# A change to a kernel

A Trainium2 kernel in raw Bass. Each change is traced through the code before it is run; then its result is given, and at the end why.

## The inputs

From the reference program:

~~~python
D_MODEL = 1024
BATCH = 1
SEQ = 1024
DEPTH = 1
DEC_BATCH = 8
DEC_SEQ = 16
PAST_LEN = 1024
CHUNK = 64
D_RNN = 1024
N_LRU_BLOCKS = 16
LRU_BLOCK = D_RNN // N_LRU_BLOCKS
CONV_W = 4
LRU_C = 8.0
SB_HEADS = 4
SB_HEAD_DIM = 128
SB_WIDTH = SB_HEADS * SB_HEAD_DIM
Q_BLOCK = 128
KEY_BLOCK = 128
ML_HEADS = 4
ML_QK_DIM = 64
ML_V_DIM = 128
ML_QK_WIDTH = ML_HEADS * ML_QK_DIM
ML_V_WIDTH = ML_HEADS * ML_V_DIM
N_BRANCH = 3
N_EXPERTS = 32
TOP_K = 4
D_FF = 512
SWIGLU_LIMIT = 7.0
SWIGLU_ALPHA = 1.702
MAX_GROUP_BLOCK = 1024
D_PLE = 256
DN_ALPHA = (2 * DEPTH) ** 0.25
DN_BETA = (8 * DEPTH) ** -0.25
LN_EPS = 1e-5
IN_WIDTHS = (D_RNN, D_RNN, SB_WIDTH, SB_WIDTH, SB_WIDTH, ML_QK_WIDTH, ML_QK_WIDTH,
             ML_V_WIDTH, ML_V_WIDTH, ML_HEADS, ML_HEADS, N_BRANCH * D_MODEL)
N_IN = sum(IN_WIDTHS)
F_GATE_OFF = sum(IN_WIDTHS[:10])
F32 = jnp.float32
kernel_name = 'hybrid_streaming_encoder_step'
~~~

The reference program's inputs, by name, type and shape:

~~~text
x_prompt: float32 [1, 1024, 1024]
x_sample: float32 [8, 16, 1024]
cache_sb_k: float32 [1, 8, 1024, 4, 128]
cache_sb_v: float32 [1, 8, 1024, 4, 128]
state_conv: float32 [1, 8, 3, 1024]
state_lru: float32 [1, 8, 1024]
state_mlstm_c: float32 [1, 8, 4, 64, 128]
state_mlstm_n: float32 [1, 8, 4, 64]
state_mlstm_m: float32 [1, 8, 4]
p_prompt: float32 [1, 1, 1024, 256]
p_sample: float32 [1, 8, 16, 256]
w_in: float32 [1, 1024, 8200]
b_in: float32 [1, 8200]
conv_w: float32 [1, 4, 1024]
conv_b: float32 [1, 1024]
lru_wr: float32 [1, 16, 64, 64]
lru_br: float32 [1, 1024]
lru_wi: float32 [1, 16, 64, 64]
lru_bi: float32 [1, 1024]
lru_lambda: float32 [1, 1024]
ml_norm_g: float32 [1, 512]
w_pa: float32 [1, 1024, 1024]
w_pb: float32 [1, 512, 1024]
w_pc: float32 [1, 512, 1024]
w_out: float32 [1, 1024, 1024]
ln1_g: float32 [1, 1024]
ln1_b: float32 [1, 1024]
router_w: float32 [1, 1024, 32]
router_b: float32 [1, 32]
exp_w1: float32 [1, 32, 1024, 1024]
exp_b1: float32 [1, 32, 1024]
exp_w2: float32 [1, 32, 512, 1024]
exp_b2: float32 [1, 32, 1024]
ple_w: float32 [1, 256, 1024]
ple_gate_w: float32 [1, 1024, 1024]
ple_gate_b: float32 [1, 1024]
ln2_g: float32 [1, 1024]
ln2_b: float32 [1, 1024]
~~~

## The kernel

This version passes the check below. Parts that the changes do not touch are left out, as marked.

~~~python
from contextlib import ExitStack, contextmanager
import numpy as np
import concourse.bass as bass
from concourse import mybir
F32 = mybir.dt.float32
I32 = mybir.dt.int32
U32 = mybir.dt.uint32
F32R = mybir.dt.float32r
ALU = mybir.AluOpType
ACT = mybir.ActivationFunctionType
AX_X = mybir.AxisListType.X
P = 128
D = 1024
DT = D // P
TP = 1024
NB, LS = 8, 16
TS = NB * LS
T = TP + TS
NT = T // P
# ... lines 20 to 28 left out
NE, TOPK, FF = 32, 4, 512
FT = FF // P
# ... lines 31 to 39 left out
SLOTS = 192
NSLOT = T * TOPK + NE * SLOTS
MAXBLK = NSLOT // SLOTS
# ... lines 43 to 48 left out
    def sem(name):
        owned.append(nc.alloc_semaphore(name))
        return owned[-1]
# ... lines 52 to 64 left out
        lo = ctx.enter_context(nc.sbuf_tensor("w_stream_low", [P, self.WR * 512], F32R, side="right"))
        self.raw, self.hi, self.lo = (t[:].rearrange("p (s n) -> p s n", n=512) for t in (raw, hi, lo))
        self.a_raw, self.a_hi, self.a_lo = (t[:, 0:3 * DT * P].rearrange("p (s k c) -> p s k c", s=3, k=DT)
                                            for t in (raw, hi, lo))
        sem = ctx.enter_context(stage_semaphores(nc))
# ... lines 70 to 118 left out
def stage_front(nc, g, x_hi, x_lo, stream):
    with ExitStack() as ctx:
        sem = ctx.enter_context(stage_semaphores(nc))
        x = ctx.enter_context(nc.sbuf_tensor("x_tokens", [P, NT, D], F32))
        rows = ctx.enter_context(nc.sbuf_tensor("vector_rows", [P, P], F32))
# ... lines 124 to 136 left out
        turned = sem("x_turned")
# ... lines 138 to 153 left out
        def part(t, n):
# ... lines 155 to 159 left out
        def _(sp):
            xp = g.x_prompt[0].rearrange("(i p) d -> i p d", p=P)
            for i in range(NT):
                sp.dma_start(x[:, i, :], xp[i] if i < NT - 1 else g.x_sample.rearrange("b t d -> (b t) d")
                             ).then_inc(x_in[i], 16)
                if i == 2:
                    for dst, src in loads:
                        sp.dma_start(dst, src).then_inc(rows_in, 16)
# ... lines 168 to 172 left out
        def _(pool):
            pool.memset(g.ident[:], 0.0).then_inc(filled, 1)
            pool.wait_ge(filled, 1)
            pool.affine_select(out=g.ident[:], in_=g.ident[:], compare_op=ALU.not_equal, fill=1.0,
                               base=0, pattern=[[-1, P]], channel_multiplier=1).then_inc(ident_ready, 1)
# ... lines 178 to 185 left out
            pool.affine_select(out=g.tri_neg[:], in_=g.tri_neg[:], compare_op=ALU.is_ge, fill=0.0,
                               base=0, pattern=[[-1, P]], channel_multiplier=1)
            pool.affine_select(out=g.tri_before[:], in_=g.tri_before[:], compare_op=ALU.is_ge, fill=0.0,
                               base=-1, pattern=[[1, P]], channel_multiplier=-1)
            pool.affine_select(out=g.strict[:], in_=g.strict[:], compare_op=ALU.is_ge, fill=0.0,
                               base=-1, pattern=[[1, P]], channel_multiplier=-1)
            pool.affine_select(out=g.strict_s[:], in_=g.strict_s[:], compare_op=ALU.is_ge, fill=0.0,
                               base=-1, pattern=[[1, P]], channel_multiplier=-1).then_inc(masks, 1)
            pool.affine_select(out=g.causal[:], in_=g.causal[:], compare_op=ALU.is_ge, fill=NEG,
                               base=0, pattern=[[1, P]], channel_multiplier=-1)
            pool.affine_select(out=g.causal_s[:], in_=g.causal_s[:], compare_op=ALU.is_ge, fill=NEG,
                               base=0, pattern=[[1, P]], channel_multiplier=-1).then_inc(masks, 1)
            pool.affine_select(out=g.sel[:], in_=g.sel[:], compare_op=ALU.not_equal, fill=1.0,
                               base=0, pattern=[[-1, H], [0, P]], channel_multiplier=1)
            pool.wait_ge(masks, 2)
            for tile, fill in ((g.strict_s, 0.0), (g.causal_s, NEG)):
                view = tile[:].rearrange("s (b t) -> s b t", t=LS)
                pool.affine_select(out=view, in_=view, compare_op=ALU.is_ge, fill=fill, base=0,
                                   pattern=[[-LS, NB], [0, LS]], channel_multiplier=1)
        @block.tensor
        def _(pe):
            pe.wait_ge(ident_ready, 1)
            for n, (i, q) in enumerate(units):
# ... lines 209 to 214 left out
                last.then_inc(turned, 1)
                if n == 9:
                    pe.wait_ge(rows_in, 16 * len(loads))
                    nc.tensor.transpose(g.bank[6][:, 0:P], rows[:], g.ident[:]).then_inc(row_turned, 1)
# ... lines 219 to 223 left out
        def _(act):
            for n in range(len(units)):
                act.wait_ge(turned, n + 1)
                nc.scalar.copy(part(x_hi, n), bank(n)).then_inc(high, 1)
# ... lines 228 to 260 left out
def stage_lru(nc, g, x_hi, x_lo, stream):
    order = [("x", 0)] + [piece for m in range(DT) for piece in (("x", m + 1), ("g", m)) if piece[1] < DT]
    at = {piece: n for n, piece in enumerate(order)}
    with ExitStack() as ctx:
        sem = ctx.enter_context(stage_semaphores(nc))
        def sb(name, shape, dt=F32):
            return ctx.enter_context(nc.sbuf_tensor(name, shape, dt))
# ... lines 268 to 406 left out
        def _(act):
# ... lines 408 to 420 left out
            def gate_tanh(m):
                for c, (lo, hi) in enumerate(CHUNKS3):
# ... lines 423 to 427 left out
                    for half in range(2):
                        rows, src = slice(64 * half, 64 * half + 64), slice(64 - 64 * half, 128 - 64 * half)
# ... lines 430 to 553 left out
def stage_ml_project(nc, g, x_hi, x_lo, turn, m, stream):
    NBK, R = 6, 3
# ... lines 556 to 558 left out
    with ExitStack() as ctx:
        sem = ctx.enter_context(stage_semaphores(nc))
        def sb(name, shape, dt=F32):
            return ctx.enter_context(nc.sbuf_tensor(name, shape, dt))
# ... lines 563 to 572 left out
        spare = k_tok[0:H].rearrange("h i d -> h (i d)")
# ... lines 574 to 601 left out
        turned = sem("g_turned")
# ... lines 603 to 683 left out
        def _(pe):
# ... lines 685 to 704 left out
            def turn_gates():
# ... lines 706 to 711 left out
                last.then_inc(turned, 1)
# ... lines 713 to 715 left out
                last.then_inc(turned, 1)
# ... lines 717 to 771 left out
        def _(dve):
# ... lines 773 to 825 left out
            dve.wait_ge(turned, 2)
# ... lines 827 to 847 left out
        def _(act):
            def gate_rows(q):
                act.wait_ge(gate_prod, q + 1)
                for c, (lo, hi) in enumerate(GATE_PARTS[q]):
                    for a, row in enumerate((ig, fg)):
                        part = 32 * a
# ... lines 854 to 905 left out
        sem = ctx.enter_context(stage_semaphores(nc))
        def sb(name, shape, dt=F32):
            return ctx.enter_context(nc.sbuf_tensor(name, shape, dt))
# ... lines 909 to 1039 left out
        sem = ctx.enter_context(stage_semaphores(nc))
# ... lines 1041 to 1043 left out
        p, half, par = self.units[u]
# ... lines 1045 to 1054 left out
def stage_sb_prompt(nc, g, qT, kT, v_tok, cache):
    units = [(h, qb) for h in range(H) for qb in (4, 3, 5, 2, 6, 1, 7, 0)]
    N, LAG, R, WR = len(units), 3, 4, 4
    groups = [(n, lo, min(lo + 4, qb + 1)) for n, (h, qb) in enumerate(units) for lo in range(0, qb + 1, 4)]
    group_of = [[i for i, (m, lo, hi) in enumerate(groups) if m == n] for n in range(N)]
    with ExitStack() as ctx:
        sem = ctx.enter_context(stage_semaphores(nc))
        def sb(name, shape):
            return ctx.enter_context(nc.sbuf_tensor(name, shape, F32))
# ... lines 1064 to 1145 left out
        def _(pool):
            for n, (h, qb) in enumerate(units):
                pool.wait_ge(sig_ready, n + 1)
                for tile, fill in ((stay, 1.0), (w, 0.0)):
                    part = tile[:, n % R, qb * P:(qb + 1) * P]
                    last = pool.affine_select(out=part, in_=part, compare_op=ALU.is_ge, fill=fill, base=-1,
                                              pattern=[[-1, P]], channel_multiplier=1)
                last.then_inc(masked, 1)
        @block.vector
        def _(dve):
            one = g.ones[:, 0:1]
            def scan(n):
                keys = (units[n][1] + 1) * P
                part = stay[:, n % R, 0:keys][:, ::-1]
# ... lines 1160 to 1174 left out
def stage_sb_sample(nc, g, qT, k_new, v_new, cache):
# ... lines 1176 to 1178 left out
    F, U, KR, VR = len(phases), len(units), cache.KR, cache.VR
    HW = HALF * P
    with ExitStack() as ctx:
        sem = ctx.enter_context(stage_semaphores(nc))
        def sb(name, shape):
            return ctx.enter_context(nc.sbuf_tensor(name, shape, F32))
# ... lines 1185 to 1233 left out
        def _(pool):
# ... lines 1235 to 1241 left out
            pool.affine_select(out=seg[:], in_=seg[:], compare_op=ALU.is_ge, fill=0.0, base=0,
                               pattern=[[-LS, NB]], channel_multiplier=1).then_inc(zeroed, 1)
            pool.wait_ge(zeroed, 3)
            pool.affine_select(out=seg[:], in_=seg[:], compare_op=ALU.is_ge, fill=0.0, base=LS - 1,
                               pattern=[[LS, NB]], channel_multiplier=-1).then_inc(seg_ready, 1)
            pool.memset(y_rows[:], 0.0).then_inc(zeroed, 1)
        @block.tensor
        def _(pe):
# ... lines 1250 to 1314 left out
            nc.tensor.transpose(g.bank[6][:, 0:P], g.strict_s[:], g.ident[:]).then_inc(mask_turned, 1)
# ... lines 1316 to 1386 left out
        def _(dve):
            one = g.ones[:, 0:1]
            def scan(f):
                p, half = phases[f]
                lo, hi = half * HW, (half + 1) * HW
                part = stay[:, p % 2, lo:hi][:, ::-1]
# ... lines 1393 to 1421 left out
            def new_left():
# ... lines 1423 to 1432 left out
                for p in range(G):
                    part = stay_new[:, p, ::-1]
# ... lines 1435 to 1462 left out
def stage_mlstm(nc, g, m, ycT, load_ahead):
    U, S_IN, E_M, G_W = range(4)
    A = HD + 1
    with ExitStack() as ctx:
        sem = ctx.enter_context(stage_semaphores(nc))
        def sb(name, shape):
            return ctx.enter_context(nc.sbuf_tensor(name, shape, F32))
# ... lines 1470 to 1558 left out
        def _(pool):
# ... lines 1560 to 1563 left out
            pool.affine_select(out=seg[:], in_=seg[:], compare_op=ALU.is_ge, fill=0.0, base=0,
                               pattern=[[-LS, NB]], channel_multiplier=1).then_inc(filled, 1)
            pool.wait_ge(filled, 3)
            pool.affine_select(out=seg[:], in_=seg[:], compare_op=ALU.is_ge, fill=0.0, base=LS - 1,
                               pattern=[[LS, NB]], channel_multiplier=-1).then_inc(filled, 1)
# ... lines 1569 to 1701 left out
        def _(dve):
# ... lines 1703 to 1767 left out
            for i in range(NT):
                for h in range(H):
                    part = hc[:, i, h * P:(h + 1) * P]
# ... lines 1771 to 1775 left out
        def sb(name, shape):
            return ctx.enter_context(nc.sbuf_tensor(name, shape, F32))
# ... lines 1778 to 1783 left out
        self.src = ((g.w_pa, DT, 0), (g.w_pb, H, 0), (g.w_pc, H, H))
# ... lines 1785 to 1793 left out
        for half in range(2):
# ... lines 1795 to 1811 left out
        half, k = divmod(n, DT)
        sp.dma_start(self.w[:, n % self.WR, :], self.source[:, k, half * 512:(half + 1) * 512]
                     ).then_inc(self.w_in[n % self.WR], 16)
def stage_mix(nc, g, mixT, yb, yc, early, out_early):
# ... lines 1816 to 1822 stand in the diff
            return ctx.enter_context(nc.sbuf_tensor(name, shape, dt))
        x_hi = sb("xT_chunk_high", [P, DT, CHUNK3], F32R)
# ... lines 1825 to 1832 left out
        sig = sb("gate_sigmoid", [P, RING, CHUNK3])
# ... lines 1834 to 1849 left out
        Y_PARTS = {0: (0, yb, 0), 1: (H, yc, 0), DT: (0, xa, 0), 2 * DT: (H, xa, H)}
# ... lines 1851 to 1870 left out
        def _(pe):
            for n, (c, r, m) in enumerate(units):
                if n >= NSET:
                    pe.wait_ge(mul_ready, n - NSET + 1)
# ... lines 1875 to 1895 left out
        def _(act):
# ... lines 1897 to 1903 left out
            def y_high_part(n):
                c = n // U
                to, src, first = Y_PARTS[n % U]
# ... lines 1907 to 1909 left out
                for k in range(H):
                    nc.scalar.copy(y_hi[:, to + k, :], src[:, first + k, cols]).then_inc(y_high, 1)
# ... lines 1912 to 1921 left out
            for n, (c, r, m) in enumerate(units):
# ... lines 1923 to 1930 left out
                if n >= RING:
                    act.wait_ge(mul_ready, n - RING + 1)
                    if adds(n - RING + 1):
                        act.wait_ge(add_ready, adds(n - RING + 1))
# ... lines 1935 to 1939 left out
        def _(dve):
# ... lines 1941 to 1945 left out
            def y_low_part(n):
                c = n // U
                to, src, first = Y_PARTS[n % U]
# ... lines 1949 to 1988 left out
def stage_out(nc, g, mixT, x1T, early, load_ahead):
    R, WR = 3, OutInputs.WR
    w, w_in = early.w, early.w_in
    pieces = [(half, k) for half in range(2) for k in range(DT)]
    with ExitStack() as ctx:
        sem = ctx.enter_context(stage_semaphores(nc))
        def sb(name, shape, dt=F32):
            return ctx.enter_context(nc.sbuf_tensor(name, shape, dt))
# ... lines 1997 to 2023 left out
        turned = sem("o_turned")
# ... lines 2025 to 2029 left out
        def _(sp):
# ... lines 2031 to 2034 left out
            for i in range(NT):
                if i >= R:
                    sp.wait_ge(x1_out[i % R], 16 * (i // R))
                    sp.wait_ge(turned, 2 * (i - R + 1))
                src = xp[i] if i < NT - 1 else g.x_sample.rearrange("b t d -> (b t) d")
                sp.dma_start(x[:, i % R, :], src).then_inc(x_in[i % R], 16)
                if i == 0:
                    for a, v in enumerate((g.ln1_g, g.ln1_b)):
                        sp.dma_start(norm[:, a, :], v.broadcast_to([P, D])).then_inc(norm_in, 16)
# ... lines 2044 to 2046 left out
        def _(pe):
            def turn(i):
# ... lines 2049 to 2052 left out
                for half in range(2):
# ... lines 2054 to 2059 left out
                    last.then_inc(turned, 1)
# ... lines 2061 to 2079 left out
        def _(dve):
# ... lines 2081 to 2094 left out
            for i in range(NT):
                s = i % R
                dve.wait_ge(x_in[s], 16 * (i // R + 1))
                for half in range(2):
                    n = 2 * i + half
                    part = x[:, s, half * 512:(half + 1) * 512]
# ... lines 2101 to 2122 left out
        def _(act):
            def move(i):
                for half in range(2):
                    n = 2 * i + half
                    act.wait_ge(turned, n + 1)
# ... lines 2128 to 2170 left out
        def sb(name, shape):
            return ctx.enter_context(nc.sbuf_tensor(name, shape, F32))
# ... lines 2173 to 2179 left out
        half, k = n // PIECES, n % PIECES
# ... lines 2181 to 2184 left out
        rows = self.g.p_prompt[0, 0, i * P:(i + 1) * P, :] if i < NT - 1 else self.g.p_sample[0].rearrange(
            "b t d -> (b t) d")
# ... lines 2187 to 2194 left out
def stage_route(nc, g, x1T, early):
    R = 3
    rw, rb, wr, p_tok, rw_in, w_in, p_in = (early.rw, early.rb, early.wr, early.p_tok, early.rw_in, early.w_in,
                                            early.p_in)
    with ExitStack() as ctx:
        sem = ctx.enter_context(stage_semaphores(nc))
        def sb(name, shape, dt=F32):
            return ctx.enter_context(nc.sbuf_tensor(name, shape, dt))
        cmp = sb("block_compare", [P, MAXBLK, NE])
# ... lines 2204 to 2218 left out
        before = sb("picked_before_tile", [P, NT + 1, NE])
        blocks = sb("blocks", [P, 4, NE])
        gsum = sb("gate_sum", [P, NT, 1])
        dest_f = sb("dest_f", [P, NT * TOPK])
        bid = sb("block_ids", [P, MAXBLK])
        ctl_f = sb("control_f", [P, 1 + MAXBLK])
        code = sb("pick_tokens_gates", [P, NT, TOPK, 2], I32)
        dest = sb("pick_slots", [P, NT * TOPK], I32)
        fill = sb("unused_slots", [P, NSLOT // 64, 2], I32)
# ... lines 2228 to 2231 left out
        bg = sb("ple_gate_bias", [P, D])
        pT_hi = sb("pT_high", [P, 2, T], F32R)
        pT_lo = sb("pT_low", [P, 2, T], F32R)
# ... lines 2235 to 2240 stand in the diff
        x_high = sem("t_x_high")
        x_split = sem("t_x_split")
# ... lines 2243 to 2269 left out
        scattered = sem("t_scattered")
# ... lines 2271 to 2281 left out
        def _(sp):
# ... lines 2283 to 2286 left out
                sp.dma_start(x1[:, n % R, :], g.x1_d[i * P:(i + 1) * P, half * 512:(half + 1) * 512]
                             ).then_inc(x1_in[n % R], 16)
# ... lines 2289 to 2294 stand in the diff
            sp.dma_start(g.table_d.rearrange("(p c) o -> p (c o)", p=64), fill[0:64].rearrange("p c o -> p (c o)")
                         ).then_inc(fill_out, 16)
# ... lines 2297 to 2299 left out
            for i in range(3, NT):
                sp.wait_ge(p_turned, (i - 3) // 2 + 1)
# ... lines 2302 to 2307 stand in the diff
            pool.wait_ge(b2_clear, 1)
            pool.memset(b2_p[:].bitcast(F32), 0.0).then_inc(b2_clear, 1)
# ... lines 2310 to 2312 left out
            pool.memset(fill[:, :, 1], 0).then_inc(ids_ready, 1)
            pool.iota(code[:, :, :, 0], pattern=[[P, NT], [0, TOPK]], base=0, channel_multiplier=1)
# ... lines 2315 to 2320 stand in the diff
            pool.wait_ge(gates_kept, 1)
            pool.wait_ge(w_split, 2 * PIECES)
            for i in range(NT):
                for k in range(TOPK):
                    c = i * TOPK + k
                    pool.indirect_dma_start(
                        out=g.table_d, out_offset=bass.IndirectOffsetOnAxis(ap=dest[:, c:c + 1], axis=0),
                        in_=code[:, i, k, :], in_offset=None).then_inc(scattered, 16)
            pool.wait_ge(scattered, 16 * NT * TOPK)
        @block.tensor
        def _(pe):
# ... lines 2332 to 2354 left out
            for i in range(NT):
# ... lines 2356 to 2358 left out
                for k in range(2):
                    last = nc.tensor.transpose(g.bank[6 + i // 2 % 2][:, (k * 2 + i % 2) * P:(k * 2 + i % 2 + 1) * P],
                                               p_tok[:, i % 3, k * P:(k + 1) * P], g.ident[:])
                if i % 2 or i == NT - 1:
                    last.then_inc(p_turned, 1)
                if i == 3:
                    pe.wait_ge(logit_moved, 3)
                    for j in range(NT):
# ... lines 2367 to 2372 stand in the diff
                    pe.wait_ge(mul_ready, n - 1)
                gate, proj = g.bank[2 + 2 * (n % 2)], g.bank[3 + 2 * (n % 2)]
                for k in range(PIECES):
# ... lines 2376 to 2379 left out
                    else:
                        if k == DT and half == 0:
                            pe.wait_ge(p_moved, i // 2 + 1)
                        hi, lo = (part[:, k - DT, i * P:(i + 1) * P] for part in (pT_hi, pT_lo))
# ... lines 2384 to 2388 left out
                        last.then_inc(w_free, 1)
# ... lines 2390 to 2395 stand in the diff
                                     start=True, stop=True).then_inc(rank_prod, 1)
                    turn_gates()
# ... lines 2398 to 2403 stand in the diff
                i, half = units[n]
# ... lines 2405 to 2443 left out
            for n, (i, half) in enumerate(units):
# ... lines 2445 to 2454 left out
                if n == 0:
                    for half in range(2):
# ... lines 2457 to 2459 left out
                        act.dma_start(g.residual_d[T + P:T + SLOTS, cols],
                                      pT_hi[0:SLOTS - P, half, 0:512].bitcast(F32)).then_inc(pad_out, 16)
# ... lines 2462 to 2465 left out
        def _(dve):
# ... lines 2467 to 2487 left out
            def add_residual(n):
# ... lines 2489 to 2498 left out
                part = x1[:, n % R, :]
# ... lines 2500 to 2541 left out
            nblk, upto, base, one = (blocks[:, a, :] for a in range(4))
            def count_blocks():
# ... lines 2544 to 2557 left out
                link(nc.vector.tensor_tensor(base, upto, nblk, ALU.subtract))
                link(nc.vector.tensor_scalar(base, base, float(SLOTS), None, ALU.mult))
            def place():
                link(nc.vector.tensor_tensor(rank[:], rank[:], base.unsqueeze(1).broadcast_to([P, NT, NE]), ALU.add))
                for k in range(TOPK):
# ... lines 2563 to 2566 left out
            def set_control():
                link(nc.vector.tensor_tensor(cmp[:], upto.unsqueeze(1).broadcast_to([P, MAXBLK, NE]),
                                             bid[:].unsqueeze(2).broadcast_to([P, MAXBLK, NE]), ALU.is_le))
                link(nc.vector.tensor_reduce(ctl_f[:, 1:], cmp[:], AX_X, ALU.add))
                link(nc.vector.tensor_scalar(ctl_f[:, 1:], ctl_f[:, 1:], float(NE - 1), None, ALU.min))
                link(nc.vector.tensor_scalar(bid[:, 0::2], bid[:, 0::2], upto[:, NE - 1:NE], None, ALU.is_lt))
# ... lines 2573 to 2578 stand in the diff
            rows_low(1)
            for c in range(5):
                n = min(2, NT - 2 * c)
                part = slice(2 * c * P, (2 * c + n) * P)
                dve.wait_ge(p_high, c + 1)
# ... lines 2584 to 2589 stand in the diff
                if n + 2 < len(units):
                    rows_low(n + 2)
# ... lines 2592 to 2596 left out
                    count_blocks()
                if n == 4:
# ... lines 2599 to 2604 stand in the diff
    HF = FF // 2
    GLU_LIMIT = float(np.float32(7.0 / (1.0 + np.exp(-1.702 * 7.0))))
    OUTS = ((6, 1, 0), (7, 1, 1), (4, 0, 0), (5, 0, 1))
    with ExitStack() as ctx:
        sem = ctx.enter_context(stage_semaphores(nc))
        def sb(name, shape, dt=F32):
            return ctx.enter_context(nc.sbuf_tensor(name, shape, dt))
        w1 = sb("expert_w1", [P, 2, DT, 2, HF])
        w2 = sb("expert_w2", [P, FT, D])
        w1_lo = sb("expert_w1_low", [P, 2, DT, 2, HF], F32R)
# ... lines 2615 to 2627 stand in the diff
        xgT = sb("slot_rowsT", [P, 2, DT, 2, SLOTS], F32R)
        hid = sb("gate_and_up", [P, 2, 2, SLOTS])
        low = sb("low_part_and_bias", [P, 2, 2, SLOTS])
        act_t = sb("expert_act", [P, 2, SLOTS])
        act_p = sb("expert_act_parts", [P, FT, 2 * SLOTS], F32R)
# ... lines 2633 to 2656 stand in the diff
        t_high = sem("e_t_high")
        t_moved = sem("e_t_moved")
# ... lines 2659 to 2687 left out
        def expert_of(eng, n):
            return eng.value_load(g.ctl[0:1, bass.ds(n + 1, 1)], min_val=0, max_val=NE - 1)
# ... lines 2690 to 2692 left out
        def _(sp):
            def load_w1(e, pair):
                src = g.exp_w1[0][bass.ds(e, 1)].rearrange("o (k p) n -> p (o k) n", p=P)
                for part in range(2):
                    lo = part * FF + pair * HF
                    sp.dma_start(w1[:, pair, :, part, :], src[:, :, lo:lo + HF]).then_inc(w1_in[pair], 16)
# ... lines 2699 to 2711 stand in the diff
            e = expert_of(sp, 1)
            sp.wait_ge(w1_split, 2)
            load_w1(e, 0)
            sp.wait_ge(w1_all_split, 1)
            load_w1(e, 1)
            def step(n, par, ahead):
# ... lines 2718 to 2721 left out
                if ahead == 2:
                    e2 = expert_of(sp, n + 2)
                    sp.wait_ge(w1_split, 3 * n + 5)
                    load_w1(e2, 0)
                    sp.wait_ge(w1_all_split, n + 2)
                    load_w1(e2, 1)
            each_block(sp, step)
        @block.gpsimd
        def _(pool):
            def wait(semaphore, value):
                pool.wait_ge(semaphore, value)
                pool.nop().then_inc(waits_passed, 1)
            def gather(n):
                pool.tensor_copy(idx[:], table[:, bass.ds(n, 1), 0:2].rearrange("p o r -> p (o r)")
                                 ).then_inc(idx_ready, 1)
                wait(idx_ready, n + 1)
                for r, (lo, rows) in enumerate(ROWS):
                    pool.indirect_dma_start(
                        out=xg[0:rows, r, :], out_offset=None, in_=g.x1_d,
                        in_offset=bass.IndirectOffsetOnAxis(ap=idx[0:rows, r:r + 1], axis=0)
                    ).then_inc(xg_in, 16)
            def keep_codes(n):
                pool.tensor_copy(out_idx[:], table[:, bass.ds(n, 1), 2:4].rearrange("p o r -> p (o r)")
                                 ).then_inc(codes_kept, 1)
                wait(codes_kept, n + 1)
            def w1_last_low_part(m):
                wait(w1_high, 4 * m + FT)
                pool.tensor_tensor(w1_chunk(w1_lo, FT - 1), w1_chunk(w1, FT - 1),
                                   w1_chunk(w1_hi, FT - 1).bitcast(F32), ALU.subtract).then_inc(w1_last_split, 1)
# ... lines 2751 to 2768 stand in the diff
            def step(n, par, ahead):
                if ahead:
                    wait(t_ready, 4 * n + 8)
                    if ahead == 2:
                        gather(n + 2)
                    w1_last_low_part(n + 1)
                keep_codes(n)
                wait(y_free, 4 * n + 8)
                for r, (lo, rows) in enumerate(ROWS):
                    pool.indirect_dma_start(
                        out=g.residual_d, out_offset=bass.IndirectOffsetOnAxis(ap=out_idx[0:rows, r:r + 1], axis=0),
                        in_=y[0:rows, r, :], in_offset=None, compute_op=ALU.add).then_inc(y_out, 16)
                wait(y_out, 32 * n + 32)
# ... lines 2782 to 2784 left out
        def _(pe):
            def turn_rows(m, q):
                pe.wait_ge(xg_in, 32 * m + 32)
                pe.wait_ge(t_moved, 4 * m + q + 1)
                for k in range(2):
                    for r, (lo, rows) in enumerate(ROWS):
                        f = 2 * q + k
                        last = nc.tensor.transpose(
                            g.bank[q % 2][:, (2 * k + r) * P:(2 * k + r + 1) * P],
                            xg[:, r, f * P:(f + 1) * P], g.ident[:])
# ... lines 2795 to 2812 stand in the diff
                n4 = 4 * n
                for f in range(FT):
                    if f < FT - 1:
# ... lines 2816 to 2821 left out
                    for part in range(2):
                        out = g.bank[2 + f % 2 * 2 + part]
                        for k in range(DT):
                            if f == 0 and part == 0 and k % 2 == 0:
                                pe.wait_ge(t_moved, n4 + k // 2 + 3)
                            hi, lo = (w1_chunk(tile, f)[:, k, part, :] for tile in (w1_hi, w1_lo))
                            nc.tensor.matmul(out[:, 0:2 * SLOTS], hi, xgT[:, par, k].rearrange("p a s -> p (a s)"),
# ... lines 2829 to 2834 left out
                for f in range(FT):
                    pe.wait_ge(w2_split, n4 + f + 1)
                    pe.wait_ge(act_split, n4 + f + 1)
                    for bank, r, half in OUTS:
                        lo, rows = ROWS[r]
# ... lines 2840 to 2842 left out
                        if r:
                            both = act_r1[:, f, :]
                            nc.tensor.matmul(out, both, w2_hi[:, f, cols], start=(f == 0), stop=False)
                            last = nc.tensor.matmul(out, both, w2_lo[:, f, cols], start=False, stop=(f == FT - 1))
                        else:
# ... lines 2848 to 2850 left out
                            last = nc.tensor.matmul(out, a_lo, w2_hi[:, f, cols], start=False, stop=(f == FT - 1))
                        if f == FT - 1:
                            last.then_inc(y_ready, 1)
            each_block(pe, step)
# ... lines 2855 to 2861 stand in the diff
                nc.scalar.copy(xgT[:, par, 2 * q:2 * q + 2, 0, :],
                               g.bank[q % 2][:].rearrange("p (k s) -> p k s", k=2)[:, :, 0:SLOTS]).then_inc(t_high, 1)
            for f in range(FT):
# ... lines 2865 to 2868 left out
            def step(n, par, ahead):
                n4 = 4 * n
                for f in range(FT):
                    act.wait_ge(h_ready, n4 + f + 1)
                    act.wait_ge(b1_picked, n + 1)
                    for part in range(2):
                        last = nc.scalar.activation(low[:, f % 2, part, :],
                                                    g.bank[2 + 2 * (f % 2) + part][:, SLOTS:2 * SLOTS],
                                                    ACT.Identity, bias=b1[:, par, part * FT + f:part * FT + f + 1])
# ... lines 2878 to 2892 left out
                for u, (bank, r, half) in enumerate(OUTS):
                    act.wait_ge(y_ready, n4 + u + 1)
                    cols = slice(half * 512, (half + 1) * 512)
                    if r:
                        nc.scalar.activation(y[0:S1, 1, cols], g.bank[bank][S1:2 * S1, :], ACT.Copy,
                                             scale=gate[S1:2 * S1, par, 1:2]).then_inc(y_low, 1)
# ... lines 2899 to 2901 left out
                if ahead:
                    w1_high_part(FT - 1, n + 1)
            each_block(act, step)
        @block.vector
        def _(dve):
            def w1_low_part(f, m4):
                dve.wait_ge(w1_high, m4 + f + 1)
                nc.vector.tensor_tensor(w1_chunk(w1_lo, f), w1_chunk(w1, f), w1_chunk(w1_hi, f).bitcast(F32),
                                        ALU.subtract).then_inc(w1_split, 1)
            def rows_low_part(par, m, q):
                dve.wait_ge(t_high, 4 * m + q + 1)
# ... lines 2913 to 2943 stand in the diff
                    for q in range(4):
                        rows_low_part(0, 0, q)
            def step(n, par, ahead):
                n4 = 4 * n
                e = expert_of(dve, n)
                nc.vector.tensor_copy(b1[:, par, :], b1T[:, bass.ds(e, 1), :].rearrange("p o f -> p (o f)")
                                      ).then_inc(b1_picked, 1)
                nc.vector.tensor_copy(gate[:, par, :], gate_table[:, bass.ds(n, 1), :].rearrange("p o r -> p (o r)")
# ... lines 2952 to 2954 left out
                for f in range(FT):
# ... lines 2956 to 2981 left out
                for u, (bank, r, half) in enumerate(OUTS[0:2]):
                    part = y[0:S1, r, half * 512:(half + 1) * 512]
                    dve.wait_ge(y_low, 2 * n + u + 1)
                    nc.vector.scalar_tensor_tensor(out=part, in0=g.bank[bank][0:S1, :], scalar=gate[0:S1, par, 1:2],
                                                   in1=part, op0=ALU.mult, op1=ALU.add).then_inc(y_free, 1)
# ... lines 2987 to 2989 left out
def stage_combine(nc, g):
    with ExitStack() as ctx:
        sem = ctx.enter_context(stage_semaphores(nc))
        def sb(name, shape):
            return ctx.enter_context(nc.sbuf_tensor(name, shape, F32))
# ... lines 2995 to 3012 left out
        def _(sp):
            for i in range(NT):
                sp.dma_start(res[:, i, :], g.residual_d[i * P:(i + 1) * P, :]).then_inc(res_in[i], 16)
                if i == 0:
                    for a, v in enumerate((g.ln2_g, g.ln2_b)):
                        sp.dma_start(norm[:, a, :], v.broadcast_to([P, D])).then_inc(norm_in, 16)
# ... lines 3019 to 3062 left out
def build_program(nc, i, o):
# ... lines 3064 to 3072 left out
    g.x1_d = nc.dram_tensor("x1_scratch", (T + 1, D), F32).ap()
    g.residual_d = nc.dram_tensor("residual_scratch", (T + SLOTS, D), F32).ap()
# ... lines 3075 to 3080 left out
    g.table_d = nc.dram_tensor("slot_table_scratch", (NSLOT, 2), I32).ap()
    with ExitStack() as ctx:
        def sb(name, shape, dt=F32):
            return ctx.enter_context(nc.sbuf_tensor(name, shape, dt))
        g.pair = bank_pairs(nc, ctx)
        g.bank = [g.pair[i // 2][:, i % 2, :] for i in range(8)]
# ... lines 3087 to 3092 stand in the diff
            g.ones, g.neg_ones, g.tri_neg, g.tri_before = (
# ... lines 3094 to 3168 left out
~~~

## The check

Each version is built for the chip and then run in the instruction-level simulator with its race detector on. The run must end, and the outputs must be finite and agree with the reference within bounds. A version can fail by a data race, a semaphore race, a deadlock, NaN or inf, wrong values, a read of memory that it has not written, or a refusal by the build. The simulator fills memory that was never written with NaN and refuses most reads of bytes that still belong to an earlier tile.

## Change 1, to the kernel above

~~~diff
--- before.py
+++ after.py
@@ -1816,7 +1816,7 @@
     ORDER = [(r, m) for r in (1, 2, 0) for m in range(DT)]
     C, U = len(CHUNKS3), len(ORDER)
     units = [(c, r, m) for c in range(C) for r, m in ORDER]
-    NSET, RING = 4, 4
+    NSET, RING = 4, 3
     with ExitStack() as ctx:
         sem = ctx.enter_context(stage_semaphores(nc))
         def sb(name, shape, dt=F32):
@@ -2235,6 +2235,22 @@
         x1 = sb("x1_rows", [P, R, 512])
         t = sb("ple_work", [P, 3, 512])
         lgT = t[0:NE].rearrange("p a n -> p (a n)")[:, 0:T]
+        b1_rows = cmp[:, NT * TOPK:NT * TOPK + 2 * P // NE, :].rearrange("p (a b) e -> p a (b e)", a=2)
+        place_of = sb("slot_place", [P, 2])
+        unused = sb("slot_unused", [P, MAXBLK])
+        spare = cmp[0:MAXBLK].rearrange("p b e -> p (b e)")
+        table_rows = spare[:, 0:2 * SLOTS]
+        table_f = spare[:, 2 * SLOTS:4 * SLOTS].rearrange("b (a s) -> b a s", a=2)
+        SLOT_ROWS = ((0, P), (P, SLOTS - P))
+        b1_in = sem("t_b1_in")
+        b1_turned = sem("t_b1_turned")
+        b1_moved = sem("t_b1_moved")
+        table_clear = sem("t_table_clear")
+        table_in = sem("t_table_in")
+        table_cast = sem("t_table_cast")
+        table_turned = sem("t_table_turned")
+        tokens_moved = sem("t_tokens_moved")
+        unused_ready = sem("t_unused_ready")
         w_high = sem("t_w_high")
         w_split = sem("t_w_split")
         w_free = sem("t_w_free")
@@ -2289,6 +2305,9 @@
             for a in range(3):
                 sp.dma_start(b2_raw[a * NE:(a + 1) * NE, :], g.exp_b2[0]).then_inc(b2_in, 16)
             sp.dma_start(bg[:], g.ple_gate_b.broadcast_to([P, D])).then_inc(bg_in, 16)
+            for half in range(2):
+                sp.dma_start(b1_rows[:, half, :], g.exp_b1[0].rearrange("e (f p) -> (e f) p", p=P)
+                             [half * P:(half + 1) * P, :]).then_inc(b1_in, 16)
             for n in range(R):
                 load_rows(n)
             sp.wait_ge(ids_ready, 1)
@@ -2302,6 +2321,9 @@
                 early.load_p(sp, i)
             for n in range(R, len(units)):
                 load_rows(n)
+            sp.wait_ge(scattered, 16 * NT * TOPK)
+            sp.dma_start(table_rows.bitcast(I32), g.table_d.rearrange("(b s) o -> b (s o)", s=SLOTS)
+                         ).then_inc(table_in, 16)
         @block.gpsimd
         def _(pool):
             pool.memset(gate_T[:].bitcast(F32), 0.0).then_inc(b2_clear, 1)
@@ -2315,6 +2337,12 @@
             pool.iota(eid[:], pattern=[[1, NE]], base=0, channel_multiplier=0, allow_small_or_imprecise_dtypes=True)
             pool.iota(bid[:], pattern=[[1, MAXBLK]], base=0, channel_multiplier=0,
                       allow_small_or_imprecise_dtypes=True).then_inc(ids_ready, 1)
+            pool.iota(place_of[:], pattern=[[P, 2]], base=0, channel_multiplier=1,
+                      allow_small_or_imprecise_dtypes=True).then_inc(table_clear, 1)
+            pool.wait_ge(table_clear, 1)
+            pool.memset(g.gate_table[:], 0.0).then_inc(table_clear, 1)
+            pool.wait_ge(table_clear, 2)
+            pool.memset(g.table[:], T).then_inc(table_clear, 1)
             pool.wait_ge(fill_out, 16)
             pool.wait_ge(ids_ready, 2)
             pool.wait_ge(dest_ready, 1)
@@ -2367,6 +2395,10 @@
                         last = nc.tensor.transpose(g.bank[0][:, j * NE:(j + 1) * NE], lgT[:, j * P:(j + 1) * P],
                                                    g.ident[0:NE, 0:NE])
                     last.then_inc(logit_prod, 1)
+                    pe.wait_ge(b1_in, 32)
+                    for j in range(2):
+                        last = nc.tensor.transpose(g.bank[1][:, j * P:(j + 1) * P], b1_rows[:, j, :], g.ident[:])
+                    last.then_inc(b1_turned, 1)
             for n, (i, half) in enumerate(units):
                 pe.wait_ge(x_split, n + 1)
                 if n >= 2:
@@ -2390,6 +2422,7 @@
                 last.then_inc(prod, 1)
                 if n == 1:
                     pe.wait_ge(picked_ready, 1)
+                    pe.wait_ge(b1_moved, 2)
                     nc.tensor.matmul(g.bank[0][:, 0:NT * NE], g.tri_before[:], picked[:].rearrange("p i e -> p (i e)"),
                                      start=True, stop=True).then_inc(rank_prod, 1)
                     nc.tensor.matmul(g.bank[1][:, 0:NT * NE], g.ones[:], picked[:].rearrange("p i e -> p (i e)"),
@@ -2398,6 +2431,11 @@
                     bias_rows(0)
                 if n:
                     bias_rows(n)
+            pe.wait_ge(table_cast, 1)
+            for a in range(2):
+                for r, (lo, rows) in enumerate(SLOT_ROWS):
+                    nc.tensor.transpose(g.bank[a][0:rows, r * 64:r * 64 + MAXBLK], table_f[:, a, lo:lo + rows],
+                                        g.ident[0:MAXBLK, 0:MAXBLK]).then_inc(table_turned, 1)
         @block.scalar
         def _(act):
             def rows_high(n):
@@ -2573,6 +2611,31 @@
                 link(nc.vector.tensor_reduce(ctl_f[:, 0:1], bid[:, 0::2], AX_X, ALU.add))
                 link(nc.vector.tensor_scalar(ctl_f[:, 0:1], ctl_f[:, 0:1], 1.0, None, ALU.subtract))
                 link(nc.vector.tensor_copy(g.ctl[:], ctl_f[:]))
+            def move_b1():
+                dve.wait_ge(b1_turned, 1)
+                turned = g.bank[1][:, 0:2 * P].rearrange("p (e f) -> p e f", e=NE)
+                nc.vector.tensor_copy(g.b1T[:, :, 0:FT], turned[:, :, 0:FT]).then_inc(b1_moved, 1)
+                nc.vector.tensor_scalar(g.b1T[:, :, FT:], turned[:, :, FT:], 1.0, None, ALU.add).then_inc(b1_moved, 1)
+            def cast_table():
+                dve.wait_ge(table_in, 16)
+                words = table_rows.rearrange("b (s a) -> b a s", a=2)
+                nc.vector.tensor_copy(table_f[:, 0, :], words[:, 0, :].bitcast(I32))
+                nc.vector.tensor_copy(table_f[:, 1, :], words[:, 1, :]).then_inc(table_cast, 1)
+            def keep_table():
+                dve.wait_ge(table_clear, 3)
+                dve.wait_ge(table_turned, 4)
+                for r, (lo, rows) in enumerate(SLOT_ROWS):
+                    tokens = g.bank[0][0:rows, r * 64:r * 64 + MAXBLK]
+                    nc.vector.tensor_copy(g.table[0:rows, :, r], tokens).then_inc(tokens_moved, 1)
+                    nc.vector.tensor_scalar(unused[0:rows, :], tokens, T - 0.5, None, ALU.is_gt).then_inc(unused_ready, 1)
+                    dve.wait_ge(unused_ready, r + 1)
+                    dve.wait_ge(tokens_moved, r + 1)
+                    nc.vector.scalar_tensor_tensor(out=g.table[0:rows, :, 2 + r], in0=unused[0:rows, :],
+                                                   scalar=place_of[0:rows, r:r + 1], in1=tokens, op0=ALU.mult,
+                                                   op1=ALU.add)
+                nc.vector.tensor_copy(g.gate_table[:, :, 0], g.bank[1][:, 0:MAXBLK])
+                for lo in (0, SLOTS - P):
+                    nc.vector.tensor_copy(g.gate_table[lo:lo + SLOTS - P, :, 1], g.bank[1][0:SLOTS - P, 64:64 + MAXBLK])
             rows_low(0)
             for n in range(PIECES):
                 weight_low(n)
@@ -2584,6 +2647,7 @@
                 nc.vector.tensor_tensor(pT_lo[:, :, part],
                                         g.bank[6 + c % 2][:].rearrange("p (k t) -> p k t", k=2)[:, :, 0:n * P],
                                         pT_hi[:, :, part].bitcast(F32), ALU.subtract).then_inc(p_moved, 1)
+            move_b1()
             pick()
             for n in range(len(units)):
                 add_bias(n)
@@ -2599,6 +2663,9 @@
                     place()
                 if n == 5:
                     set_control()
+                if n == 2 * NT - 2:
+                    cast_table()
+            keep_table()
 def stage_experts(nc, g):
     S0, S1 = P, SLOTS - P
     ROWS = ((0, S0), (S0, S1))
@@ -2615,13 +2682,9 @@
         w2_lo = sb("expert_w2_low", [P, FT, D], F32R)
         w1_hi = sb("expert_w1_high", [P, 2, DT, 2, HF], F32R)
         w2_hi = sb("expert_w2_high", [P, FT, D], F32R)
-        b1T = sb("expert_b1T", [P, NE, DT])
+        b1T, table, gate_table = g.b1T, g.table, g.gate_table
         b1 = sb("expert_b1", [P, 2, DT])
-        table = sb("slot_table", [P, MAXBLK, 4], I32)
-        gate_table = sb("slot_gate_table", [P, MAXBLK, 2])
         gate = sb("slot_gates", [P, 2, 2])
-        place = sb("slot_place", [P, 2])
-        unused = sb("slot_unused", [P, MAXBLK])
         out_idx = sb("slot_rows_out", [P, 2], I32)
         idx = sb("slot_tokens", [P, 2], I32)
         xg = sb("slot_rows", [P, 2, D])
@@ -2633,24 +2696,13 @@
         act_hi, act_r1 = act_p[:, :, 0:SLOTS], act_p[:, :, S0:S0 + 2 * S1]
         act_lo = (act_p[:, :, SLOTS + S1:], act_p[:, :, SLOTS:SLOTS + S1])
         y = sb("expert_y", [P, 2, D])
-        b1_rows = y[:, 0, 0:2 * P].rearrange("p (a c) -> p a c", a=2)
-        table_rows = y[0:MAXBLK, 1, 0:2 * SLOTS]
-        table_f = y[0:MAXBLK, 1, 2 * SLOTS:4 * SLOTS].rearrange("b (a s) -> b a s", a=2)
-        b1_in = sem("e_b1_in")
-        table_in = sem("e_table_in")
-        table_cast = sem("e_table_cast")
-        table_turned = sem("e_table_turned")
-        table_ready = sem("e_table_ready")
         rows_cleared = sem("e_rows_cleared")
-        place_ready = sem("e_place_ready")
-        unused_ready = sem("e_unused_ready")
         gate_picked = sem("e_gate_picked")
         idx_ready = sem("e_idx_ready")
         codes_kept = sem("e_codes_kept")
-        b1_turned = sem("e_b1_turned")
-        b1_moved = sem("e_b1_moved")
         b1_picked = sem("e_b1_picked")
         xg_in, y_out = (sem(f"e_{n}") for n in ("xg_in", "y_out"))
+        w1_first_in = sem("e_w1_first_in")
         w1_in = [sem(f"e_w1_in{pair}") for pair in range(2)]
         w2_in = sem("e_w2_in")
         t_ready = sem("e_t_ready")
@@ -2699,13 +2751,12 @@
             def load_w2(e):
                 sp.dma_start(w2[:], g.exp_w2[0][bass.ds(e, 1)].rearrange("o (k p) n -> p (o k) n", p=P)
                              ).then_inc(w2_in, 16)
-            sp.dma_start(table_rows.bitcast(I32), g.table_d.rearrange("(b s) o -> b (s o)", s=SLOTS)
-                         ).then_inc(table_in, 16)
-            for half in range(2):
-                sp.dma_start(b1_rows[:, half, :], g.exp_b1[0].rearrange("e (f p) -> (e f) p", p=P)
-                             [half * P:(half + 1) * P, :]).then_inc(b1_in, 16)
             e = expert_of(sp, 0)
-            load_w1(e, 0)
+            src = g.exp_w1[0][bass.ds(e, 1)].rearrange("o (k p) n -> p (o k) n", p=P)
+            for f, landed in enumerate((w1_first_in, w1_in[0])):
+                for part in range(2):
+                    lo = part * FF + f * P
+                    sp.dma_start(w1[:, 0, :, part, f * P:(f + 1) * P], src[:, :, lo:lo + P]).then_inc(landed, 16)
             sp.wait_ge(xg_in, 32)
             load_w1(e, 1)
             load_w2(e)
@@ -2751,18 +2802,9 @@
                 wait(w1_last_split, m + 1)
                 wait(w1_split, 3 * m + 3)
                 pool.nop().then_inc(w1_all_split, 1)
-            pool.iota(place[:], pattern=[[P, 2]], base=0, channel_multiplier=1,
-                      allow_small_or_imprecise_dtypes=True).then_inc(place_ready, 1)
-            wait(place_ready, 1)
-            pool.memset(gate_table[:], 0.0).then_inc(place_ready, 1)
-            wait(place_ready, 2)
-            pool.memset(table[:], T).then_inc(rows_cleared, 1)
-            wait(rows_cleared, 1)
+            gather(0)
             pool.memset(xg[S1:P, 1, :], 0.0).then_inc(rows_cleared, 1)
-            wait(rows_cleared, 2)
             pool.nop().then_inc(y_left, 1)
-            pool.wait_ge(table_ready, 7)
-            gather(0)
             pool.wait_ge(t_ready, 4)
             gather(1)
             w1_last_low_part(0)
@@ -2795,18 +2837,7 @@
                 last.then_inc(t_ready, 1)
             for s, credits in ((t_moved, 2), (h_free, 2), (y_free, 4)):
                 nc.tensor.nop().then_inc(s, credits)
-            pe.wait_ge(b1_in, 32)
-            for half in range(2):
-                last = nc.tensor.transpose(g.bank[2][:, half * P:(half + 1) * P], b1_rows[:, half, :], g.ident[:])
-            last.then_inc(b1_turned, 1)
-            pe.wait_ge(table_cast, 1)
-            for a in range(2):
-                for r, (lo, rows) in enumerate(ROWS):
-                    nc.tensor.transpose(g.bank[3 + 2 * a + r][0:rows, 0:MAXBLK], table_f[:, a, lo:lo + rows],
-                                        g.ident[0:MAXBLK, 0:MAXBLK]).then_inc(table_turned, 1)
-            pe.wait_ge(b1_moved, 2)
-            pe.wait_ge(table_ready, 7)
-            pe.wait_ge(rows_cleared, 2)
+            pe.wait_ge(rows_cleared, 1)
             for q in range(4):
                 turn_rows(0, q)
             def step(n, par, ahead):
@@ -2855,7 +2886,10 @@
         @block.scalar
         def _(act):
             def w1_high_part(f, m):
-                act.wait_ge(w1_in[f // 2], 32 * m + 32)
+                if f == 0 and isinstance(m, int):
+                    act.wait_ge(w1_first_in, 32)
+                else:
+                    act.wait_ge(w1_in[f // 2], 32 * m + 32)
                 nc.scalar.copy(w1_chunk(w1_hi, f), w1_chunk(w1, f)).then_inc(w1_high, 1)
             def rows_high_part(par, m, q):
                 act.wait_ge(t_ready, 4 * m + q + 1)
@@ -2913,31 +2947,6 @@
                 hi, lo = (xgT[:, par, 2 * q:2 * q + 2, a, :] for a in range(2))
                 nc.vector.tensor_tensor(lo, g.bank[q % 2][:].rearrange("p (k s) -> p k s", k=2)[:, :, 0:SLOTS],
                                         hi.bitcast(F32), ALU.subtract).then_inc(t_moved, 1)
-            dve.wait_ge(table_in, 16)
-            words = table_rows.rearrange("b (s a) -> b a s", a=2)
-            nc.vector.tensor_copy(table_f[:, 0, :], words[:, 0, :].bitcast(I32))
-            nc.vector.tensor_copy(table_f[:, 1, :], words[:, 1, :]).then_inc(table_cast, 1)
-            dve.wait_ge(rows_cleared, 1)
-            for r, (lo, rows) in enumerate(ROWS):
-                tokens = g.bank[3 + r][0:rows, 0:MAXBLK]
-                dve.wait_ge(table_turned, r + 1)
-                nc.vector.tensor_copy(table[0:rows, :, r], tokens).then_inc(table_ready, 1)
-                nc.vector.tensor_scalar(unused[0:rows, :], tokens, T - 0.5, None, ALU.is_gt).then_inc(unused_ready, 1)
-                dve.wait_ge(unused_ready, r + 1)
-                nc.vector.scalar_tensor_tensor(out=table[0:rows, :, 2 + r], in0=unused[0:rows, :],
-                                               scalar=place[0:rows, r:r + 1], in1=tokens, op0=ALU.mult, op1=ALU.add
-                                               ).then_inc(table_ready, 1)
-                dve.wait_ge(table_ready, 2 * r + 2)
-            dve.wait_ge(table_turned, 4)
-            nc.vector.tensor_copy(gate_table[:, :, 0], g.bank[5][:, 0:MAXBLK]).then_inc(table_ready, 1)
-            for lo in (0, S1):
-                nc.vector.tensor_copy(gate_table[lo:lo + S1, :, 1], g.bank[6][0:S1, 0:MAXBLK]).then_inc(table_ready, 1)
-            dve.wait_ge(table_ready, 7)
-            dve.wait_ge(b1_turned, 1)
-            turned = g.bank[2][:, 0:2 * P].rearrange("p (e f) -> p e f", e=NE)
-            nc.vector.tensor_copy(b1T[:, :, 0:FT], turned[:, :, 0:FT]).then_inc(b1_moved, 1)
-            nc.vector.tensor_scalar(b1T[:, :, FT:], turned[:, :, FT:], 1.0, None, ALU.add).then_inc(b1_moved, 1)
-            dve.wait_ge(b1_moved, 2)
             for f in range(FT - 1):
                 w1_low_part(f, 0)
                 if f == 0:
@@ -3087,6 +3096,9 @@
         g.ident, g.eps = sb("ident", [P, P]), sb("ln_eps", [P, 1])
         g.gates = sb("expert_gates", [P, NT * TOPK])
         g.ctl = sb("loop_control", [P, 1 + MAXBLK], I32)
+        g.table = sb("slot_table", [P, MAXBLK, 4], I32)
+        g.gate_table = sb("slot_gate_table", [P, MAXBLK, 2])
+        g.b1T = sb("expert_b1T", [P, NE, D // P])
         with ExitStack() as trunk:
             def tb(name, shape):
                 return trunk.enter_context(nc.sbuf_tensor(name, shape, F32))
~~~

### Trace

1. Hunks.
- stage_mix: `RING` 4→3; `sig` shrinks to 3 slots.
- stage_route: `b1_rows`, `spare`, `table_rows`, `table_f` become views of `cmp`; new tiles `place_of`, `unused`; nine semaphores.
- SP: two `b1_rows` loads (`b1_in`); table load after `scattered` (`table_in`).
- Pool: iota, two memsets (`table_clear`).
- PE: b1 transposes into bank 1; `b1_moved` wait; four table transposes into banks 0 and 1.
- DVE: `move_b1`, `cast_table`, `keep_table`.
- stage_experts: table and b1 set-up removed on all engines; first w1 load split (`w1_first_in`); `gather(0)` moved ahead of the `xg` memset; `rows_cleared` 2→1.
- build_program: `g.table`, `g.gate_table`, `g.b1T` persist.

2. Shapes. T=1152, NT=9, NSLOT=4608+6144=10752, MAXBLK=56. `cmp` holds 56×32=1792 words per partition. `b1_rows` is rows 36:44, words 1152..1407. `table_rows` is words 0..383 and `table_f` words 384..767, on partitions 0..55. The three views are disjoint. Row 36 = NT·TOPK suggests that `pick` or `place` use rows below it; those lines are left out. The persistent tiles take 896+448+1024=2368 bytes; the total cannot be formed.

3. RING. The waits use `n - RING + 1`: n=3 waits `mul_ready`≥1, the reader of slot 0. The last unit, n=71, waits for 69, the multiply that reads unit 68, slot 2, and for the `add_ready` count of its add. PE's `NSET=4` wait is looser and adds no cycle. The slot indexing lines are left out.

4. b1 path. The DMAs give `b1_in`=32 and PE waits 32. Does bank 1 still have a reader at that point? At `i == 3` PE first waits `logit_moved`≥3, which covers the three logit chunk moves; the bank numbers of those chunks are left out. `move_b1` waits `b1_turned`≥1, and the rank matmul into bank 1 waits `b1_moved`≥2. A cycle would need PE's b1 transposes to wait on something after `move_b1`; they come at i=3, before the unit loop, and `pick` follows `move_b1`, so none forms. `set_control` overwrites all of `cmp` at n=5. The chain SP write → `b1_in` → transposes → `b1_turned` → DVE orders it.

5. Table load into `cmp`. `set_control` writes and reduces `cmp` on DVE at n=5, after `place` at n=4. SP waits `scattered`≥16·36=576, the full total. The scatter waits `dest_ready`, which `place` raises, so `scattered` orders `place` before the load. Is `set_control` ordered before it too? SP runs `load_rows(n)` up to n=17 before the table load. Slot n%3 is reused, so load 17 must follow the consumer of unit 14, whose `add_residual` stands on DVE well after n=5. The wait itself (lines 2283 to 2286) is left out. If it is a DVE semaphore, the `link`ed `set_control` instructions precede it. No race follows from the printed lines.

6. Deadlock at the tail. `cast_table` runs on DVE at n=16 and waits `table_in`. SP needs load 17 issued, which depends on unit 14, and `scattered`, which depends on `dest_ready` (n=4), `gates_kept` and `w_split`, all earlier. PE waits `table_cast` only after its last unit; unit 17 waits `mul_ready`≥16 and `x_split`≥18, the latter from `rows_low(17)` at n=15. Only a DVE lag left out could close a cycle; none is printed.

7. Table transposes into banks 0 and 1. The earlier users are the logit and b1 transposes, the rank products and perhaps `bias_rows` and `turn_gates`, whose banks are left out. `bias_rows(17)` precedes the table transposes on PE, and `add_residual(17)` on DVE comes after `cast_table` (n=16). If `bias_rows` writes bank 0 or 1, a transpose could overlap the read of its product with only `table_cast` between them. The old version also kept units in banks 2 to 5 and p turns in 6 and 7, which leaves 0 and 1 as the banks that neither of these uses. This suspicion stays open on unseen lines. Columns written: 0..55 and 64..119, fp32, one bank each.

8. `keep_table`. It waits `table_clear`≥3, incremented serially on Pool with waits between, and `table_turned`≥4, the total. For r=0: copy (`tokens_moved`=1), compare (`unused_ready`=1), both waited, then `scalar_tensor_tensor` reads `unused[0:128]` and writes `g.table[:, :, 2]`. For r=1: the copy writes `g.table[0:64, :, 1]`, then the compare overwrites `unused[0:64]`. The old code put `dve.wait_ge(table_ready, 2 * r + 2)` after the `scalar_tensor_tensor`; the new code has neither increment nor wait there. So the read of `unused` at r=0 and its rewrite at r=1 are ordered only by the in-order DVE queue, with one instruction between. The Trainium skill, VectorE: DVE Perf Modes, warns of stale data for a read after a write on one engine; this case is a write after a read, which it does not cover. The read comes first in the stream and the write two instructions later, so values hold; whether the detector accepts it is not settled by printed lines. The r=1 copy interleaves with the words `[:, :, 2]` but touches different elements. Operands: one PSUM tensor input (`tokens`), SBUF `unused` and `place_of` both from partition 0. The `gate_table` copies read 64 partitions of bank 1 and write to 0:64 and 64:128, after the memset through `table_clear`.

9. stage_experts, Pool. New order: `gather(0)`, then `pool.memset(xg[S1:P, 1, :])`. The gather DMAs write `xg[0:128, 0]` and `xg[0:64, 1]`; the memset writes `xg[64:128, 1]`. They are disjoint. PE waits `rows_cleared`≥1 and `xg_in`≥32. `gather(1)` waits `t_ready`≥4, after PE read `xg`. `table`, `gate_table` and `b1T` are read across the stage boundary; the block-end barrier is left out, and `g.ctl` crosses it by the same route. The removed `wait(rows_cleared, 2)` preceded only a nop crediting `y_left`, and `y` no longer holds staging data.

10. w1 split. Chunk f=0 (columns 0:128, both parts) gives `w1_first_in`=32; chunk f=1 gives `w1_in[0]`=32, the same count as before for m=0. In the prologue m is the int 0 (call left out): f=0 waits `w1_first_in`, f=1 waits `w1_in[0]`≥32. `load_w1(e, 0)` for block 1 waits `w1_split`≥2, so `w1_in[0]` goes 32→64 with no overlap. The danger is `isinstance(m, int)` with f=0 for m≥1. `n` comes from `each_block` with `bass.ds(n + 1, 1)` and a block count in `g.ctl`, which points to a register loop, with `par` and `ahead` static. A peeled block with an int `n` would wait only on `w1_first_in`≥32 and read the next expert's w1 unordered. `each_block` is left out. Whether `w1_chunk(w1, 0)` is exactly `w1[:, 0, :, :, 0:128]` is also unseen, though `[:, k, part, :]` and `f // 2` fit that shape.

11. Removed PE waits. `table_ready` and `b1_moved` guarded banks 2 to 6 against set-up reads that are now gone from this stage; `turn_rows` uses banks 0 and 1, last read by `keep_table` in the previous block.

12. Weighing. No fault is certain on the printed lines. The possible ones, in order met: the table DMA over `cmp` (closed by the `load_rows` chain, partly unseen), the transposes into banks 0 and 1 against a late bias read, the unguarded rewrite of `unused`, and the `isinstance` branch. All would show as a data race. The riskiest access that can be traced is the table path into `cmp`, PSUM and `g.table`, closed by `sp.wait_ge(scattered, 16 * NT * TOPK)`, `pe.wait_ge(table_cast, 1)` and `dve.wait_ge(table_turned, 4)`. The forecast is a pass, with a data race as the next most likely result.

Verdict before the run: it passes the check (chance of passing: 57 in 100).

### Result

The version failed with a data race.

~~~text
RaceCondition: Single-core race (core 0)
WRITE(slot_unused) without proper synchronization with prior op READ(slot_unused) which is DVE instruction #1336, but this WRITE is only synchronized with DVE instructions through #1335.
Prior Instruction I-16045 : DVE TensorScalarPtr wait:S[t_tokens_moved]>=1 out=[dt.int32@slot_table_set+2:[[224, 128], [4, 56]]] in=[dt.float32@slot_unused_set:[[56, 128], [1, 56]], dt.float32@slot_place_set:[[2, 128], [1, 1]], dt.float32@banks0_1_set:[[1024, 128], [1, 56]]] op0=AluOpType.mult reverse0=False op1=AluOpType.add reverse1=False apply_transpose=False is_tensor_scalar_addr=False is_scalar_tensor_tensor=True is_tensor_tensor_scan=False negate_second_output=False 
Current Instruction I-16047 : DVE TensorScalarPtr out=[dt.float32@slot_unused_set:[[56, 64], [1, 56]]] in=[dt.float32@banks0_1_set+64:[[1024, 64], [1, 56]], 1151.5] op0=AluOpType.is_gt reverse0=False op1=AluOpType.bypass reverse1=False apply_transpose=False is_tensor_scalar_addr=False is_scalar_tensor_tensor=False is_tensor_tensor_scan=False negate_second_output=False  update:S[t_unused_ready]++1
~~~

## Trying a fix

Step 8 found this: read #1336 (I-16045) is the r=0 `scalar_tensor_tensor`, and write I-16047, synchronized only through #1335, is the r=1 compare rewriting `unused`. A repair must count the read's completion; `tokens_moved` can carry it, with `2 * r + 1` for the copy.

~~~diff
--- before.py
+++ after.py
@@ -2630,8 +2630,9 @@
                     nc.vector.tensor_scalar(unused[0:rows, :], tokens, T - 0.5, None, ALU.is_gt).then_inc(unused_ready, 1)
                     dve.wait_ge(unused_ready, r + 1)
-                    dve.wait_ge(tokens_moved, r + 1)
+                    dve.wait_ge(tokens_moved, 2 * r + 1)
                     nc.vector.scalar_tensor_tensor(out=g.table[0:rows, :, 2 + r], in0=unused[0:rows, :],
                                                    scalar=place_of[0:rows, r:r + 1], in1=tokens, op0=ALU.mult,
-                                                   op1=ALU.add)
+                                                   op1=ALU.add).then_inc(tokens_moved, 1)
+                    dve.wait_ge(tokens_moved, 2 * r + 2)
                 nc.vector.tensor_copy(g.gate_table[:, :, 0], g.bank[1][:, 0:MAXBLK])
                 for lo in (0, SLOTS - P):
~~~

`tokens_moved` now counts 1 and 2 for r=0, 3 and 4 for r=1, each increment followed by its wait on DVE, so the r=1 compare follows the r=0 read. No tile or semaphore is added, and no wait depends on another engine. The expert stage has possibly not been reached; its split w1 load, the `isinstance` branch and the reordered `gather(0)` could still hide a fault. Chance of passing: 80 in 100.

The patched version passed the check.

The pass confirms that the increment after `scalar_tensor_tensor` and the wait for `2 * r + 2` order its read of `unused` before the next trip's compare; the patched version was not run on a chip. It cures the fault and keeps the whole change. It gives up any overlap of the r=0 read with the r=1 copy, and of the r=1 read with the first `gate_table` copy. A slice of `unused` per `r` would also do, so the statement above that a repair must count the read's completion was too strong.

## Why change 1 failed

The race message shows the rule for these two DVE instructions: the detector does not count a write after a read as ordered by queue order; a wait or an explicit drain that covers the read is needed. Before the change, `.then_inc(table_ready, 1)` and `dve.wait_ge(table_ready, 2 * r + 2)` protected the pair. Harm on a chip is unsettled: the Trainium skill, VectorE: DVE Perf Modes, reports stale data for a same-engine read after a write, and this is a write after a read.

The trace in hindsight. Step 8 named the exact pair and the lost guard: "the new code has neither increment nor wait there". It then closed on "so values hold; whether the detector accepts it is not settled by printed lines", which let DVE queue order stand in for completion. The removed `dve.wait_ge(table_ready, 2 * r + 2)` sat inside the loop, between that read and the next trip's rewrite, and was the sign that the order needed a semaphore.

Step 12, "No fault is certain on the printed lines", was false. This pair is fully printed and lacks a semaphore on every schedule, yet step 12 only listed it among the possible faults and called the table path the riskiest access.

Step 5 stated as fact that `place` raises `dest_ready`, and step 3's n=71 assumed three chunks; neither is printed. The lines suspected in steps 5, 7 and 10 stand unchanged in the patched version, and the check accepted them. Step 8's 64 partitions of bank 1 fit only the last two `gate_table` copies; the first, from `g.bank[1][:, 0:MAXBLK]`, reads 128. Step 9's "preceded only a nop" was also not exact: in the old order `gather(0)` stood behind `wait(rows_cleared, 2)` as well.

To carry over. When a raw Bass loop is moved and a same-engine increment and wait drop out, check whether a scratch tile read on one trip is rewritten on the next. With no wait or explicit drain between them that covers the read's completion, the race detector reports the write even on the in-order DVE queue.
